# A change to a kernel

A Trainium2 kernel in Tile. Each change is traced through the code before it is run; then its result is given, and at the end why.

## The inputs

From the reference program:

~~~python
D_MODEL = 1024
BATCH = 1
SEQ = 1024
DEPTH = 1
GRID_W = 64
CTX_LEN = 256
N_MIXERS = 2
M_HEADS = 4
M_DV = D_MODEL // M_HEADS
M_DK = M_DV // 2
M_CHUNK = 128
M_PROJ = 2 * M_HEADS * M_DK + 2 * M_HEADS * M_DV + 4 * M_HEADS
F_GROUPS = 8
F_GROUP_DIM = D_MODEL // F_GROUPS
FFN_DIM = 2816
CONV_W = 3
EPS = 1e-6
kernel_name = "hybrid_mlstm_fourier_dit_block"
_drawn_inputs = setup_inputs
def setup_inputs(seed: int = 0) -> dict:
    key = jax.random.key(seed)
    ks = jax.random.split(key, 24)
    D, F = D_MODEL, FFN_DIM
    NA = (DEPTH + N_MIXERS - 1) // N_MIXERS
    NB = DEPTH // N_MIXERS
    nrm = jax.random.normal
    x = nrm(ks[0], (BATCH, SEQ, D), jnp.float32)
    c = nrm(ks[1], (BATCH, D), jnp.float32)
    ctx = nrm(ks[2], (BATCH, CTX_LEN, D), jnp.float32)
    c_ctx = nrm(ks[3], (D,), jnp.float32)
    ada_w = nrm(ks[4], (DEPTH, D, 6 * D), jnp.float32) * D ** -0.5
    ada_b = 0.02 * nrm(ks[5], (DEPTH, 6 * D), jnp.float32)
    pre_mix_g = 1.0 + 0.05 * nrm(ks[6], (DEPTH, D), jnp.float32)
    post_mix_g = 1.0 + 0.05 * nrm(ks[7], (DEPTH, D), jnp.float32)
    pre_ffn_g = 1.0 + 0.05 * nrm(ks[8], (DEPTH, D), jnp.float32)
    post_ffn_g = 1.0 + 0.05 * nrm(ks[9], (DEPTH, D), jnp.float32)
    ffn_up_w = nrm(ks[10], (DEPTH, D, 2 * F), jnp.float32) * D ** -0.5
    ffn_conv_w = nrm(ks[11], (DEPTH, CONV_W, F), jnp.float32) * CONV_W ** -0.5
    ffn_conv_b = 0.02 * nrm(ks[12], (DEPTH, F), jnp.float32)
    ffn_down_w = nrm(ks[13], (DEPTH, F, D), jnp.float32) * F ** -0.5
    m_in_w = nrm(ks[14], (NA, D, M_PROJ), jnp.float32) * D ** -0.5
    lin_b = 0.02 * nrm(ks[15], (NA, M_PROJ - 4 * M_HEADS), jnp.float32)
    f_base = jnp.linspace(3.0, 6.0, M_HEADS, dtype=jnp.float32)
    gn = 0.1 * nrm(ks[16], (NA, 4, M_HEADS), jnp.float32)
    gate_b = gn + jnp.stack([jnp.zeros_like(f_base), f_base, jnp.zeros_like(f_base), f_base])[None]
    m_in_b = jnp.concatenate([lin_b, gate_b.reshape(NA, 4 * M_HEADS)], axis=-1)
    m_norm_g = 1.0 + 0.05 * nrm(ks[17], (NA, M_HEADS * M_DV), jnp.float32)
    m_out_w = nrm(ks[18], (NA, M_HEADS * M_DV, D), jnp.float32) * (M_HEADS * M_DV) ** -0.5
    f_out_w = nrm(ks[19], (NB, D, D), jnp.float32) * D ** -0.5
    f_out_b = 0.02 * nrm(ks[20], (NB, D), jnp.float32)
    return {"x": x, "c": c, "ctx": ctx, "c_ctx": c_ctx,
            "ada_w": ada_w, "ada_b": ada_b,
            "pre_mix_g": pre_mix_g, "post_mix_g": post_mix_g,
            "pre_ffn_g": pre_ffn_g, "post_ffn_g": post_ffn_g,
            "ffn_up_w": ffn_up_w, "ffn_conv_w": ffn_conv_w, "ffn_conv_b": ffn_conv_b,
            "ffn_down_w": ffn_down_w,
            "m_in_w": m_in_w, "m_in_b": m_in_b, "m_norm_g": m_norm_g, "m_out_w": m_out_w,
            "f_out_w": f_out_w, "f_out_b": f_out_b}
def setup_inputs(seed=0):
    import zlib
    import numpy as np
    out = dict(_drawn_inputs(seed))
    spreads = {}
    factors = {'ffn_conv_b': 7.751}
    for name, (base, spread) in spreads.items():
        noise = np.random.default_rng([zlib.crc32(name.encode()), seed]).standard_normal(out[name].shape)
        drawn = base * np.exp(spread * noise) if base else spread * noise
        out[name] = __import__('jax').numpy.asarray(drawn.astype(out[name].dtype))
    for name, factor in factors.items():
        out[name] = (out[name] * factor).astype(out[name].dtype)
    return out
~~~

## The kernel

This version passes the check below. Parts that the changes do not touch are left out, as marked.

~~~python
from contextlib import ExitStack
import concourse.bass as bass
import concourse.tile as tile
from concourse import bass_utils, mybir
from concourse.masks import make_identity
from concourse._compat import with_exitstack
F32 = mybir.dt.float32
F32R = mybir.dt.float32r
AF = mybir.ActivationFunctionType
ALU = mybir.AluOpType
AX = mybir.AxisListType
P = 128
D = 1024
T = 1024
TC = 256
H = 4
DK = 128
DV = 256
VA = DV + 2
F = 2816
KT = D // P
NF = F // P
NCH = T // P
NJ = NCH + 2
GW = 64
EPS = 1e-6
NEG = -1.0e30
U_Q, U_K, U_O = 0, 4, 8
U_V = 16
U_OUT = U_V + 6
U_UP = U_OUT + 8
U_DN = U_UP + 2 * NF
N_UNITS = U_DN + NF
C_ADAB = 0
C_QB, C_KB, C_OB = 48, 52, 56
C_NG = 64
C_PREMIX, C_POSTMIX, C_PREFFN, C_POSTFFN = 72, 80, 88, 96
C_CW = 104
C_CB = C_CW + 3 * NF
N_COLS = C_CB + NF
@with_exitstack
def kernel_body(
# ... lines 43 to 53 stand in the diff
):
# ... lines 55 to 61 stand in the diff
    PS = psum.tile([P, 8, 512], F32, name="PS")
    O_QKV = (0, 4884)
    O_CB = O_QKV[1] + 4884
# ... lines 65 to 77 stand in the diff
    make_identity(nc, ident)
    ones = const.tile([P, 1], F32, name="ones")
    dve.memset(ones, 1.0)
    mhalf = const.tile([P, 4], F32, name="mhalf")
    dve.memset(mhalf, -0.5)
    cols = const.tile([P, N_COLS], F32, name="cols")
    nc.sync.dma_start(cols, cols_in)
    mask = const.tile([P, 2, P], F32, name="mask")
    dve.memset(mask, 0.0)
    pool.affine_select(mask[:, 0], mask[:, 0], pattern=[[1, P]], compare_op=ALU.is_ge,
                       fill=NEG, base=0, channel_multiplier=-1)
    pool.affine_select(mask[:, 1], mask[:, 1], pattern=[[-1, P]], compare_op=ALU.is_ge,
                       fill=NEG, base=0, channel_multiplier=1)
    qkb = const.tile([P, 4], F32, name="qkb")
    KS = DK ** -0.5
    dve.tensor_scalar(qkb, cols[:, C_KB:C_KB + 4], KS, None, op0=ALU.mult)
    A1 = const.tile([P, 2, KT], F32, name="A1")
    B1 = const.tile([P, 2, KT], F32, name="B1")
    A2 = const.tile([P, KT], F32, name="A2")
    B2 = const.tile([P, KT], F32, name="B2")
# ... lines 98 to 124 stand in the diff
        pe.matmul(o, lh, rl, start=False, stop=False)
        pe.matmul(o, ll, rh, start=False, stop=last)
    def mtile_k(bank, un, kt, t0, n, first, last):
        hi, lo = un
        mm3(PS[:, bank, :n],
            (hi[:, kt * P:(kt + 1) * P], lo[:, kt * P:(kt + 1) * P]),
            (xT(kt, 0, t0, n), xT(kt, 1, t0, n)), first, last)
    def q_ap(h, t0, n):
        o = O_QKV[h % 2]
        return a(o + t0, n)
    def k_ap(h, t0, n):
        o = O_QKV[h % 2] + 1024
        return a(o + t0, n)
    def v_ap(h):
        o = O_QKV[h % 2] + 2304
        return a(o, NJ * VA).rearrange("p (c v) -> p c v", v=VA)
    def evac_q(h, bank, t0, n):
# ... lines 142 to 169 stand in the diff
        s = accs[:, 0:1] if which == 0 else accs[:, 2:3]
        t = accs[:, 1:2] if which == 0 else accs[:, 3:4]
        ada_unit(2 * kt, which, s)
        ada_unit(2 * kt + 1, which, t)
        dve.scalar_tensor_tensor(s, s, cols[:, C_ADAB + 2 * kt:C_ADAB + 2 * kt + 1], ones,
# ... lines 175 to 206 stand in the diff
        return acc_i[0]
    B_TR, B_S, B_NUM, B_DC = 3, 4, 5, 7
    GT = const.tile([P, NJ, 16], F32, name="GT")
# ... lines 210 to 216 stand in the diff
    def v_chunk(h, vu, n, c):
        bank = acc_bank()
        for kt in range(KT):
            (hi, lo), o = vu[kt]
            mm3(PS[:, bank, :n],
                (xT(kt, 0, c * P, P), xT(kt, 1, c * P, P)),
                (hi[:, o:o + n], lo[:, o:o + n]), kt == 0, kt == KT - 1)
        dve.tensor_tensor(v_ap(h)[:, c, 0:DV], PS[:, bank, :DV], vb[:, :DV], op=ALU.add)
        if h == 0:
            j = c - 8 if c >= 8 else c + 2
            dve.tensor_tensor(GT[:, j], PS[:, bank, DV:272], vb[:, DV:272], op=ALU.add)
    def load_vb(h):
        nc.sync.dma_start(vb[:, :DV], vbias_in[:, h * DV:(h + 1) * DV].broadcast_to([P, DV]))
# ... lines 230 to 248 stand in the diff
            if not rest:
                return
            u = rest.pop(0)
            i = u - 16
            ada_unit(u, 0, accs[:, 4 + i:5 + i])
            if not rest:
                b = cols[:, C_ADAB + 16:C_ADAB + 48]
                r = accs[:, 4:36]
                dve.tensor_tensor(r, r, b, op=ALU.add)
                dve.tensor_copy(B2, accs[:, 4:12])
                dve.scalar_tensor_tensor(A2, accs[:, 12:20], 1.0, cols[:, C_PREFFN:C_PREFFN + KT],
# ... lines 260 to 275 stand in the diff
    a_t = const.tile([P, P], F32, name="a_t")
    def g4(t):
        return t.rearrange("p (d r) -> p d r", d=2)[:, :, :40].rearrange("p d (h j) -> p d h j", h=4)
    gtmp = [O_BC + i * P for i in range(14)]
    cum = a(gtmp[0], 2 * P).rearrange("p (d t) -> p d t", d=2)
    dve.tensor_scalar(cum, mask, 1.0, None, op0=ALU.add)
    dve.tensor_scalar(cum, cum, 0.0, None, op0=ALU.max)
    LI, FF, E1, LF, BB, ML, MM, CMR, CMT, Z1, Z2 = [a(o, P) for o in gtmp[2:13]]
    for t in (LI, FF, u_t):
        dve.memset(t, 0.0)
    for t, o in ((LI, 0), (FF, 4)):
        g = g4(t)
        dve.tensor_copy(g[:, 0], GT[:, :, o:o + 4].rearrange("p j h -> p h j"))
        dve.tensor_copy(g[:, 1, :, 0:2], GT[:, 1::-1, 8 + o:12 + o].rearrange("p j h -> p h j"))
        dve.tensor_copy(g[:, 1, :, 2:], GT[:, 9:1:-1, 8 + o:12 + o].rearrange("p j h -> p h j"))
    dve.scalar_tensor_tensor(E1, FF, -1.0, FF, op0=ALU.mult, op1=ALU.min)
    act.activation(E1, E1, AF.Exp)
    act.activation(E1, E1, AF.Ln, bias=1.0)
    dve.scalar_tensor_tensor(LF, FF, 0.0, E1, op0=ALU.min, op1=ALU.subtract)
    gb = PS[:, B_TR]
    for d in range(2):
        pe.matmul(gb[:, d * 64:(d + 1) * 64], cum[:, d], LF[:, d * 64:(d + 1) * 64], start=True, stop=True)
    pe.matmul(gb[:, 128:256], ones.broadcast_to([P, P]), LF, start=True, stop=True)
    dve.tensor_copy(BB, gb[:, 0:128])
    dve.tensor_copy(Z1, gb[:, 128:256])
    dve.tensor_tensor(u_t, LI, BB, op=ALU.subtract)
    pe.transpose(gb[:, 0:128], u_t, ident)
# ... lines 303 to 309 left out
    pe.transpose(gb[:, 0:128], CMR, ident)
    pe.matmul(gb[:, 128:256], cml.broadcast_to([P, P]), ident, start=True, stop=True)
    dve.tensor_copy(CMT, gb[:, 0:128])
    dve.tensor_copy(E1, gb[:, 128:256])
    dve.tensor_scalar(g4(E1)[:, :, :, 0], g4(E1)[:, :, :, 0], 0.0, None, op0=ALU.max)
    dve.memset(LF, 0.0)
    dve.memset(g4(LF)[:, :, :, 0], NEG)
    dve.tensor_copy(g4(LF)[:, 0, :, 1:], g4(Z1)[:, 0, :, :9])
    dve.tensor_copy(g4(LF)[:, 1, :, 1:], g4(Z1)[:, 1, :, :9])
    dve.tensor_tensor_scan(ML, LF, E1, 0.0, op0=ALU.add, op1=ALU.max)
    dve.memset(MM, 0.0)
    for d in range(2):
        dve.tensor_tensor(g4(MM)[:, d, :, 1:], g4(ML)[:, d, :, :9], g4(Z1)[:, d, :, :9], op=ALU.add)
    dve.tensor_tensor(a_t, MM, ML, op=ALU.subtract)
    dve.tensor_tensor(ws_t, u_t, ML, op=ALU.subtract)
    dve.tensor_tensor(CMT, CMT, MM, op=ALU.max)
    dve.tensor_tensor(Z1, MM, CMT, op=ALU.subtract)
    dve.scalar_tensor_tensor(fl_t, BB, -1.0, CMT, op0=ALU.mult, op1=ALU.subtract)
    act.activation(a_t, a_t, AF.Exp)
    act.activation(ws_t, ws_t, AF.Exp)
    act.activation(fl_t, fl_t, AF.Exp)
    act.activation(Z1, Z1, AF.Exp)
    pe.transpose(gb[:, 0:128], CMT, ident)
    pe.transpose(gb[:, 128:256], Z1, ident)
    mw = a(O_BC + 2048, 2 * P)
# ... lines 335 to 343 stand in the diff
            c = j + 8 if j < 2 else j - 2
        else:
            c = 9 - j
        ctr[0] += 1
        kp = wk(1024 + (ctr[0] % 3) * P, P)
        col = 64 * d + 10 * h + j
        pe.transpose(PS[:, B_TR, :P], k_ap(h, c * P, P), ident)
        act.activation(kp, PS[:, B_TR, :P], AF.Copy, scale=ws_t[:, col:col + 1])
        pe.matmul(PS[:, B_DC, :257], kp, v_ap(h)[:, c, :257], start=True, stop=True)
        if src is None:
            dve.tensor_copy(dst, PS[:, B_DC, :257])
        else:
            dve.scalar_tensor_tensor(dst, src, a_t[:, col:col + 1], PS[:, B_DC, :257],
                                     op0=ALU.mult, op1=ALU.add)
    def cb(i):
        return a(O_CB + i * VA, 257)
    def cf(i):
        return a(O_CF + (i % 2) * VA, 257)
    bci = [0]
    def mlstm(h):
        bc = []
        for half in range(2):
            o = O_BC + (bci[0] % 2) * 2048
            bci[0] += 1
            t = a(o, 2048).rearrange("p (d j m t) -> p d j m t", d=2, j=4, m=2)
            bc.append(t)
        def load_bc(half):
            t = bc[half]
            for d in range(2):
                j0 = (2 + 4 * half) if d == 0 else (6 - 4 * half)
                r0 = 64 * d + 10 * h + j0
# ... lines 375 to 386 stand in the diff
        for j in range(2, 9):
            i = 9 - j
            state_step(h, 1, j, cb(i), cb(i - 1))
        state_step(h, 0, 0, None, cf(0))
        state_step(h, 0, 1, cf(0), cf(1))
        load_bc(1)
        for i in range(NCH):
            half, sl = i // 4, i % 4
            t = bc[half]
            slots = (sl, 3 - sl)
            cst = (cf(i + 1), cb(i))
            E = wk((i % 2) * 512, 256).rearrange("p (d t) -> p d t", d=2)
            sT = wk((i % 2) * 512 + 256, 256).rearrange("p (d t) -> p d t", d=2)
            colj = (10 * h + 2 + i, 64 + 10 * h + 9 - i)
            pe.matmul(PS[:, B_S, :P], k_ap(h, i * P, P), q_ap(h, i * P, P), start=True, stop=True)
            for d in range(2):
                act.activation(E[:, d], t[:, d, slots[d], 0], AF.Exp, bias=u_t[:, colj[d]:colj[d] + 1])
            dve.tensor_tensor(sT, E, PS[:, B_S:B_S + 1, :P].broadcast_to([P, 2, P]), op=ALU.mult)
            for d in range(2):
                pe.matmul(PS[:, B_NUM + d, :257], t[:, d, slots[d], 1], cst[d], start=True, stop=False)
            for d in range(2):
                pe.matmul(PS[:, B_NUM + d, :257], sT[:, d], v_ap(h)[:, i, :257], start=False, stop=True)
            if i < NCH - 1:
                state_step(h, 0, 2 + i, cf(i + 1), cf(i))
            den = PS[:, B_NUM:B_NUM + 2, 256]
            r = st[:, 32 + 4 * (i % 2):34 + 4 * (i % 2)]
            step = colj[1] - colj[0]
# ... lines 414 to 463 stand in the diff
        for c in range(2):
            for j in range(4):
                ct = 4 * c + j
# ... lines 467 to 569 stand in the diff
        return aTs[f][:, lo]
    pair = [0]
    def ffn_up(f):
        bg = (pair[0] % 4) * 2
        pair[0] += 1
        for s, b in ((0, bg), (1, bg + 1)):
            hi, lo = unit(w[U_UP + 2 * f + s])
            for kt in range(KT):
                mm3(PS[:, b], (hi[:, kt * P:(kt + 1) * P], lo[:, kt * P:(kt + 1) * P]),
                    (x2(kt, 0), x2(kt, 1)), kt == 0, kt == KT - 1)
        gc = FB[:, f % 2]
        cw = [cols[:, C_CW + t * NF + f:C_CW + t * NF + f + 1] for t in range(3)]
        act.activation(gc, PS[:, bg], AF.Identity, scale=cw[1], bias=cols[:, C_CB + f:C_CB + f + 1])
        g3 = PS[:, bg].rearrange("p (r t) -> p r t", t=GW)
        c3 = gc.rearrange("p (r t) -> p r t", t=GW)
        dve.scalar_tensor_tensor(c3[:, :, 1:], g3[:, :, :GW - 1], cw[0], c3[:, :, 1:], op0=ALU.mult, op1=ALU.add)
        dve.scalar_tensor_tensor(c3[:, :, :GW - 1], g3[:, :, 1:], cw[2], c3[:, :, :GW - 1], op0=ALU.mult, op1=ALU.add)
        act.activation(gc, gc, AF.Silu)
        af = FB[:, 2 + f % 2]
        dve.tensor_tensor(af, gc, PS[:, bg + 1], op=ALU.mult)
        split(aT(f, 0), aT(f, 1), af)
    for half in range(2):
# ... lines 592 to 608 stand in the diff
    wi = g["m_in_w"][0]
    bi = g["m_in_b"][0]
    def col(v):
        return v.reshape(-1, P).T
    def mt(m):
        return m.reshape(KT, P, P).transpose(1, 0, 2).reshape(P, KT * P)
    units = []
    for base, n in ((0, 4), (512, 4), (2048, 8)):
        for i in range(n):
            units.append(mt(wi[:, base + i * P:base + (i + 1) * P]))
    for h in range(1, H):
        for hf in range(2):
            m = wi[hf * 512:(hf + 1) * 512, 1024 + h * DV:1024 + (h + 1) * DV]
            units.append(m.reshape(4, P, DV).transpose(1, 0, 2).reshape(P, 1024))
    def ku(m):
        return m.reshape(2, P, 512).transpose(1, 0, 2).reshape(P, 1024)
    wo = g["m_out_w"][0]
    for ch in range(2):
        for k in range(4):
            units.append(ku(wo[k * 256:(k + 1) * 256, ch * 512:(ch + 1) * 512]))
    up = g["ffn_up_w"][0]
    for f in range(NF):
        units.append(mt(up[:, F + f * P:F + (f + 1) * P]))
        units.append(mt(up[:, f * P:(f + 1) * P]))
    dn = g["ffn_down_w"][0]
    for ch in range(2):
# ... lines 635 to 640 stand in the diff
    for i, (k0, k1) in enumerate(((0, 3), (3, 6), (6, 8))):
        wv0[i, :, :(k1 - k0) * 272] = wv[k0:k1].transpose(1, 0, 2).reshape(P, -1)
    aw = g["ada_w"][0].T.reshape(6, KT, P, D)
    ab = g["ada_b"][0].reshape(6, KT, P)
    order = []
    for kt in range(KT):
        order += [(1, kt), (0, kt)]
    for part in (3, 4, 2, 5):
        order += [(part, kt) for kt in range(KT)]
    ada = np.stack([aw[p_, k] for p_, k in order])
    adab = np.stack([ab[p_, k] for p_, k in order], axis=1)
    cw = g["ffn_conv_w"][0]
    cols = np.concatenate(
        [adab, col(bi[0:512]), col(bi[512:1024]), col(bi[2048:3072]), col(g["m_norm_g"][0]),
         col(g["pre_mix_g"][0]), col(g["post_mix_g"][0]), col(g["pre_ffn_g"][0]), col(g["post_ffn_g"][0]),
# ... lines 656 to 666 stand in the diff
    import concourse.tile as _tile
    from concourse import mybir as _mybir
    from concourse.bass_utils import run_bass_kernel_spmd as _run
    packed = _pack(inputs)
    nc = _bacc.Bacc("TRN2", target_bir_lowering=False, num_devices=1)
    arrays, args = {}, []
    for name in _ARGS:
        v = _np.ascontiguousarray(packed[name])
        arrays[f"in_{name}_dram"] = v
        args.append(nc.dram_tensor(f"in_{name}_dram", v.shape, _mybir.dt.from_np(v.dtype), kind="ExternalInput").ap())
    args.append(nc.dram_tensor("out_0_dram", (T, D), F32, kind="ExternalOutput").ap())
    with _tile.TileContext(nc) as tc:
        kernel_body(tc, *args)
    r = _run(nc, [arrays], core_ids=[0])
    got = r.results[0]["out_0_dram"]
    return got.reshape(1, T, D)
~~~

## The check

Each version is built for the chip and then run in the instruction-level simulator with its race detector on. The run must end, and the outputs must be finite and agree with the reference within bounds. A version can fail by a data race, a semaphore race, a deadlock, NaN or inf, wrong values, a read of memory that it has not written, or a refusal by the build. The simulator fills memory that was never written with NaN and refuses most reads of bytes that still belong to an earlier tile. Tile gives a tile its slot at its first write; tiles of one tag take their slots in the order in which the code first writes them, while other ready work may be reordered; a deadlock over slots is found when the kernel is built.

## Change 1, to the kernel above

~~~diff
--- before.py
+++ after.py
@@ -43,11 +43,15 @@
     ctx: ExitStack,
     tc: tile.TileContext,
     x: bass.AP,
+    x_perm: bass.AP,
+    xT_in: bass.AP,
     ctx_in: bass.AP,
+    ctxT_in: bass.AP,
     crow: bass.AP,
     ada: bass.AP,
     cols_in: bass.AP,
     vbias_in: bass.AP,
+    wp0: bass.AP,
     wv0: bass.AP,
     w: bass.AP,
     out: bass.AP,
@@ -55,7 +59,7 @@
     nc = tc.nc
     pe, act, dve, pool = nc.tensor, nc.scalar, nc.vector, nc.gpsimd
     const = ctx.enter_context(tc.tile_pool(name="const", bufs=1))
-    wraw = ctx.enter_context(tc.tile_pool(name="wraw", bufs=4))
+    wraw = ctx.enter_context(tc.tile_pool(name="wraw", bufs=3))
     whl = ctx.enter_context(tc.tile_pool(name="whl", bufs=3))
     psum = ctx.enter_context(tc.tile_pool(name="psum", bufs=1, space=bass.MemoryType.PSUM))
     dram = ctx.enter_context(tc.tile_pool(name="dram", bufs=1, space=bass.MemoryType.DRAM))
@@ -65,13 +69,14 @@
     O_CF = O_CB + NCH * VA
     O_BC = O_CF + 2 * VA
     O_WK = O_BC + 2 * 2048
-    N_MIX = O_WK + 3328
+    N_MIX = O_WK + 4736
     mixer = ExitStack()
-    xpool = ExitStack()
+    left = ExitStack()
     MIX = mixer.enter_context(
         tc.tile_pool(name="mix", bufs=1, side="right", reuse_waits="tile")).tile([P, N_MIX], F32, name="MIX")
-    XT = xpool.enter_context(
-        tc.tile_pool(name="xt", bufs=1, side="left", reuse_waits="tile")).tile([P, KT * 2560], F32R, name="XT")
+    lpool = left.enter_context(tc.tile_pool(name="lpool", bufs=1, side="left", reuse_waits="tile"))
+    XT = [lpool.tile([P, KT, 2, 512], F32R, name=f"XT{i}", tag=f"half{i}") for i in range(2)]
+    XTC = lpool.tile([P, KT, 2, 256], F32R, name="XTC", tag="ctx")
     def a(off, n):
         return MIX[:, off:off + n]
     ident = const.tile([P, P], F32, name="ident")
@@ -98,27 +103,29 @@
     G12 = const.tile([P, 2, KT], F32, name="G12")
     accs = const.tile([P, 64], F32, name="accs")
     st = const.tile([P, 64], F32, name="st")
-    hsp = dram.tile([T, D], F32, name="hsp")
+    hsp = dram.tile([2, D, 512], F32, name="hsp")
     osp = dram.tile([KT, 2, P, 512], F32, name="osp")
-    x1sp = dram.tile([T, D], F32, name="x1sp")
+    x1sp = dram.tile([2, 4, P, D], F32, name="x1sp")
+    x2sp = dram.tile([2, D, 512], F32, name="x2sp")
     mwsp = dram.tile([P, 2 * P], F32, name="mwsp")
     def load_raw(src, n=1024):
         raw = wraw.tile([P, 1024], F32, name="raw")
         nc.sync.dma_start(raw[:, :n], src)
         return raw
-    def unit(src, n=1024):
+    def unit(src, n=1024, eng=dve):
         raw = load_raw(src, n)
         hi = whl.tile([P, 1024], F32R, name="whi")
         lo = whl.tile([P, 1024], F32R, name="wlo")
         act.copy(hi[:, :n], raw[:, :n])
-        dve.tensor_tensor(lo[:, :n], raw[:, :n], hi.bitcast(F32)[:, :n], op=ALU.subtract)
+        eng.tensor_tensor(lo[:, :n], raw[:, :n], hi.bitcast(F32)[:, :n], op=ALU.subtract)
         return hi, lo
     def xT(kt, lo, t0, n):
-        o = kt * 2560 + lo * 1280 + t0
-        return XT[:, o:o + n]
-    def split(dst_hi, dst_lo, src):
+        if t0 >= T:
+            return XTC[:, kt, lo, t0 - T:t0 - T + n]
+        return XT[t0 // 512][:, kt, lo, t0 % 512:t0 % 512 + n]
+    def split(dst_hi, dst_lo, src, eng=dve):
         act.copy(dst_hi, src)
-        dve.tensor_tensor(dst_lo, src, dst_hi.bitcast(F32), op=ALU.subtract)
+        eng.tensor_tensor(dst_lo, src, dst_hi.bitcast(F32), op=ALU.subtract)
     def mm3(o, lhs, rhs, first, last):
         (lh, ll), (rh, rl) = lhs, rhs
         pe.matmul(o, lh, rh, start=first, stop=False)
@@ -142,28 +149,45 @@
         act.activation(q_ap(h, t0, n), PS[:, bank, :n], AF.Identity, bias=cols[:, C_QB + h:C_QB + h + 1])
     def evac_k(h, bank, t0, n):
         act.activation(k_ap(h, t0, n), PS[:, bank, :n], AF.Identity, bias=qkb[:, h:h + 1], scale=KS)
-    O_SILX = O_WK + 2304
+    O_V0 = O_QKV[0] + 2304
     O_V1 = O_QKV[1] + 2304
-    O_SILC = O_V1 + 1024
-    O_XN = O_CB
-    sil = [a(O_SILX, 1024), a(O_SILC, 1024)]
+    sil = [a(O_WK + 3712, 1024), a(O_V1, 1024)]
+    RS = a(O_WK, T + TC)
+    crow_sb = [a(O_QKV[0] + i * 1024, 1024)[0:1] for i in range(2)]
+    onesrow = const.tile([1, P], F32, name="onesrow")
+    dve.memset(onesrow, 1.0)
     for i in range(2):
-        nc.sync.dma_start(sil[i], crow[i:i + 1].broadcast_to([P, 1024]))
-    for i in range(2):
-        act.activation(sil[i], sil[i], AF.Silu)
-    def xn(i):
-        return a(O_XN + i * 1024, 1024)
+        nc.sync.dma_start(crow_sb[i], crow[i:i + 1])
+        act.activation(crow_sb[i], crow_sb[i], AF.Silu)
+    def bcast_sil(i, bank):
+        for c in range(2):
+            sl = slice(c * 512, (c + 1) * 512)
+            pe.matmul(PS[:, bank + c], onesrow, crow_sb[i][:, sl], start=True, stop=True)
+            act.copy(sil[i][:, sl], PS[:, bank + c])
+    bcast_sil(0, 4)
+    bcast_sil(1, 4)
     def rstd_of(dst, ssum, n, width=1):
         dve.tensor_scalar(dst, ssum, 1.0 / n, EPS, op0=ALU.mult, op1=ALU.add)
         pool.tensor_tensor(dst, dst, mhalf[:, :width], op=ALU.pow)
-    junk_p = O_V1
-    def norm_tile(slot, src, s):
-        nc.sync.dma_start(xn(slot), src)
-        act.activation(a(junk_p, 1024), xn(slot), AF.Square, accum_out=st[:, s:s + 1])
-        rstd_of(st[:, s:s + 1], st[:, s:s + 1], D)
-        dve.tensor_scalar(xn(slot), xn(slot), st[:, s:s + 1], None, op0=ALU.mult)
+    def stat(i, src):
+        xs = a(x_slots[i], 1024)
+        nc.sync.dma_start(xs, src)
+        act.activation(xs, xs, AF.Square, accum_out=st[:, i:i + 1])
+        rstd_of(st[:, i:i + 1], st[:, i:i + 1], D)
+    def stat_rows(s0, n, bank):
+        for i in range(n):
+            pe.matmul(PS[:, bank, i * P:(i + 1) * P], st[:, s0 + i:s0 + i + 1].broadcast_to([P, P]), ident,
+                      start=True, stop=True)
+        act.copy(RS[:, s0 * P:(s0 + n) * P], PS[:, bank, :n * P])
+    ada_i = [0]
+    ada_slots = []
     def ada_unit(u, which, dst):
-        raw = load_raw(ada[u])
+        if ada_slots:
+            ada_i[0] += 1
+            raw = a(ada_slots[ada_i[0] % len(ada_slots)], 1024)
+            nc.sync.dma_start(raw, ada[u])
+        else:
+            raw = load_raw(ada[u])
         dve.scalar_tensor_tensor(raw, raw, 1.0, sil[which], op0=ALU.mult, op1=ALU.mult,
                                  accum_out=dst)
     def ada_mix(kt, which):
@@ -175,32 +199,46 @@
                                  op0=ALU.add, op1=ALU.add)
         dve.tensor_tensor(A1[:, which, kt:kt + 1], s, cols[:, C_PREMIX + kt:C_PREMIX + kt + 1], op=ALU.mult)
         dve.tensor_tensor(B1[:, which, kt:kt + 1], t, cols[:, C_ADAB + 2 * kt + 1:C_ADAB + 2 * kt + 2], op=ALU.add)
-    for i in range(NCH):
-        norm_tile(i, x[i * P:(i + 1) * P, :], i)
-    def make_xT(kt, which, half, bank, tmp):
-        n, t0, base = (512, half * 512, half * 4) if which == 0 else (256, 1024, 0)
-        for j in range(n // P):
-            pe.transpose(PS[:, bank, j * P:(j + 1) * P], xn(base + j)[:, kt * P:(kt + 1) * P], ident)
-        tm = a(tmp, n)
-        act.activation(tm, PS[:, bank, :n], AF.Identity, scale=A1[:, which, kt:kt + 1], bias=B1[:, which, kt:kt + 1])
-        split(xT(kt, 0, t0, n), xT(kt, 1, t0, n), tm)
-    first_units = []
+    xs_i = [0]
+    def make_xT(kt, which, t0, n, src, slots):
+        xs_i[0] += 1
+        xt = a(slots[xs_i[0] % len(slots)], n)
+        nc.sync.dma_start(xt, src)
+        dve.scalar_tensor_tensor(xt, xt, A1[:, which, kt:kt + 1], RS[:, t0:t0 + n], op0=ALU.mult, op1=ALU.mult)
+        tm = a(O_WK + T + TC + (xs_i[0] % 2) * 512, n)
+        act.activation(tm, xt, AF.Identity, bias=B1[:, which, kt:kt + 1])
+        split(xT(kt, 0, t0, n), xT(kt, 1, t0, n), tm, pool)
+    oi = [0]
+    def evac_o(ft, off=3712):
+        def f(bank, t0, n):
+            oi[0] += 1
+            ob = a(O_WK + off + (oi[0] % 2) * 512, 512)
+            act.activation(ob.rearrange("p (q c r) -> p c q r", q=4, c=4),
+                           PS[:, bank].rearrange("p (c q r) -> p c q r", c=4, q=4),
+                           AF.Identity, bias=cols[:, C_OB + ft:C_OB + ft + 1])
+            act.dma_start(osp[ft, t0 // 512], ob)
+        return f
+    x_slots = [O_CB, O_CB + 1024, O_WK + 2688, O_WK + 1408,
+               O_CB, O_CB + 1024, O_BC, O_BC + 1024, O_BC + 2048, O_BC + 3072]
+    ada_slots[:] = [O_BC, O_BC + 1024, O_BC + 2048, O_BC + 3072]
+    ada_mix(0, 0)
+    for i in range(4):
+        stat(i, x[i * P:(i + 1) * P, :])
+    stat_rows(0, 4, 7)
     for kt in range(KT):
-        ada_mix(kt, 0)
-        if kt < 3:
-            first_units.append(unit(w[(U_Q, U_K, U_Q + 1)[kt]]))
-        for half in range(2):
-            make_xT(kt, 0, half, 6 + half, O_V1 + half * 512)
-        if kt < 2:
-            continue
-        for kk in ([0, 1, 2] if kt == 2 else [kt]):
-            for ui in range(3):
-                for half in range(2):
-                    mtile_k(2 * ui + half, first_units[ui], kk, half * 512, 512, kk == 0, kk == KT - 1)
-    for half in range(2):
-        evac_q(0, half, half * 512, 512)
-        evac_k(0, 2 + half, half * 512, 512)
-        evac_q(1, 4 + half, half * 512, 512)
+        if kt:
+            ada_mix(kt, 0)
+        make_xT(kt, 0, 0, 512, xT_in[kt, :, 0:512], [O_V0 + i * 512 for i in range(3)])
+        hi, lo = unit(wp0[kt])
+        for m in range(8):
+            mm3(PS[:, m], (hi[:, m * P:(m + 1) * P], lo[:, m * P:(m + 1) * P]),
+                (xT(kt, 0, 0, 512), xT(kt, 1, 0, 512)), kt == 0, kt == KT - 1)
+    evac_q(0, 0, 0, 512)
+    evac_k(0, 1, 0, 512)
+    evac_q(1, 2, 0, 512)
+    evac_k(1, 3, 0, 512)
+    for m in range(4):
+        evac_o(m, 2688)(4 + m, 0, 512)
     acc_i = [0]
     def acc_bank():
         acc_i[0] = (acc_i[0] + 1) % 3
@@ -210,7 +248,7 @@
     vb = const.tile([P, 272], F32, name="vb")
     def v_units(h):
         if h == 0:
-            us = [unit(wv0[0][:, :816], 816), unit(wv0[1][:, :816], 816), unit(wv0[2][:, :544], 544)]
+            us = [unit(wv0[0][:, :816], 816), unit(wv0[1][:, :816], 816, pool), unit(wv0[2][:, :544], 544, pool)]
             return [(us[kt // 3], (kt % 3) * 272) for kt in range(KT)], 272
         us = [unit(w[U_V + 2 * (h - 1)]), unit(w[U_V + 2 * (h - 1) + 1])]
         return [(us[kt // 4], (kt % 4) * 256) for kt in range(KT)], 256
@@ -230,19 +268,6 @@
         if h == 0:
             nc.sync.dma_start(vb[:, DV:272], vbias_in[:, D:D + 16].broadcast_to([P, 16]))
         dve.memset(v_ap(h)[:, :, DV:VA], 1.0)
-    load_vb(0)
-    vu0, nv0 = v_units(0)
-    for c in range(4):
-        v_chunk(0, vu0, nv0, c)
-    for i in range(2):
-        norm_tile(i, ctx_in[i * P:(i + 1) * P, :], 8 + i)
-    for c in range(4, NCH):
-        v_chunk(0, vu0, nv0, c)
-    for kt in range(KT):
-        ada_mix(kt, 1)
-        make_xT(kt, 1, 0, 6 + kt % 2, O_V1 + (kt % 2) * 512)
-    for c in (8, 9):
-        v_chunk(0, vu0, nv0, c)
     rest = list(range(16, 48))
     def ada_rest(n):
         for _ in range(n):
@@ -260,16 +285,47 @@
                                          op0=ALU.add, op1=ALU.mult)
                 dve.tensor_tensor(G12[:, 0], accs[:, 20:28], cols[:, C_POSTMIX:C_POSTMIX + KT], op=ALU.mult)
                 dve.tensor_tensor(G12[:, 1], accs[:, 28:36], cols[:, C_POSTFFN:C_POSTFFN + KT], op=ALU.mult)
-    def mtile(idx, evac, blocks):
-        un = unit(w[idx])
+    def mtile(idx, evac, blocks, eng=dve):
+        un = unit(w[idx], 1024, eng)
         for t0, n in blocks:
             bank = acc_bank()
             for kt in range(KT):
                 mtile_k(bank, un, kt, t0, n, kt == 0, kt == KT - 1)
             evac(bank, t0, n)
     LAT = [(0, 512), (512, 512)]
+    LAT0 = [(0, 512)]
+    LAT1 = [(512, 512)]
+    YT, HS = [], []
     CTX = [(1024, 256)]
-    mtile(U_K, lambda b, t0, n: evac_k(0, b, t0, n), CTX)
+    load_vb(0)
+    vu0, nv0 = v_units(0)
+    for i in range(4, 8):
+        stat(i, x[i * P:(i + 1) * P, :])
+    for c in range(4):
+        v_chunk(0, vu0, nv0, c)
+    stat_rows(4, 4, B_TR)
+    v1_slots = [O_V1 + 1024 + i * 512 for i in range(3)]
+    for kt in range(KT):
+        make_xT(kt, 0, 512, 512, xT_in[kt, :, 512:1024], v1_slots)
+    mtile(U_O + 4, evac_o(4, 2688), LAT0, pool)
+    for i in range(2):
+        stat(8 + i, ctx_in[i * P:(i + 1) * P, :])
+    for c in range(4, NCH):
+        v_chunk(0, vu0, nv0, c)
+    stat_rows(8, 2, B_TR)
+    mtile(U_Q, lambda b, t0, n: evac_q(0, b, t0, n), LAT1, pool)
+    mtile(U_O + 5, evac_o(5, 2688), LAT0, pool)
+    for kt in range(KT):
+        if kt >= 4 and kt - 4 < 2:
+            f = [6, 7][kt - 4]
+            mtile(U_O + f, evac_o(f, 2688), LAT0, pool)
+        ada_mix(kt, 1)
+        make_xT(kt, 1, 1024, 256, ctxT_in[kt], v1_slots)
+    vu0, nv0 = v_units(0)
+    for c in (8, 9):
+        v_chunk(0, vu0, nv0, c)
+    mtile(U_K, lambda b, t0, n: evac_k(0, b, t0, n), LAT1 + CTX, pool)
+    ada_slots.clear()
     u_t = const.tile([P, P], F32, name="u_t")
     ws_t = const.tile([P, P], F32, name="ws_t")
     fl_t = const.tile([P, P], F32, name="fl_t")
@@ -335,9 +391,12 @@
     dve.tensor_scalar(mw[:, 0:128], gb[:, 0:128], -1.0, None, op0=ALU.mult)
     dve.tensor_copy(mw[:, 128:256], gb[:, 128:256])
     pool.dma_start(mwsp, mw)
-    hss = const.tile([P, NCH, H], F32, name="hss")
+    hss = const.tile([P, H, NCH], F32, name="hss")
     def wk(o, n):
         return a(O_WK + o, n)
+    def hbuf(g):
+        return wk(1408 + (g % 5) * 256, 256)
+    HT = wk(2688, 1024).rearrange("p (b c r) -> p b c r", b=8, c=4)
     ctr = [0]
     def state_step(h, d, j, src, dst):
         if d == 0:
@@ -375,12 +434,12 @@
                 src = mwsp[r0:r0 + 4].rearrange("(o r) m -> o (r m)", o=1).broadcast_to([P, 1024])
                 nc.sync.dma_start(t[:, d].rearrange("p j m t -> p (j m t)"), src)
             for d in range(2):
-                pool.tensor_tensor(t[:, d, :, 0], t[:, d, :, 0],
+                dve.tensor_tensor(t[:, d, :, 0], t[:, d, :, 0],
                                    mask[:, d:d + 1].broadcast_to([P, 4, P]), op=ALU.add)
                 qv = q_ap(h, half * 512, 512).rearrange("p (c t) -> p c t", c=4)
                 if d == 1:
                     qv = qv[:, ::-1]
-                pool.tensor_tensor(t[:, d, :, 1], t[:, d, :, 1], qv, op=ALU.mult)
+                dve.tensor_tensor(t[:, d, :, 1], t[:, d, :, 1], qv, op=ALU.mult)
         load_bc(0)
         state_step(h, 1, 0, None, cf(0))
         state_step(h, 1, 1, cf(0), cb(7))
@@ -414,50 +473,65 @@
             dve.tensor_tensor(r, den, fl_t[:, colj[0]:colj[1] + 1:step], op=ALU.max)
             dve.scalar_tensor_tensor(r, den, -1.0, r, op0=ALU.mult, op1=ALU.max)
             dve.reciprocal(r, r)
-            hb = wk(1408 + (i % 3) * 256, 256)
+            hb = hbuf(h * NCH + i)
             act.activation(hb, PS[:, B_NUM, :256], AF.Copy, scale=r[:, 0:1])
             dve.scalar_tensor_tensor(hb, PS[:, B_NUM + 1, :256], r[:, 1:2], hb, op0=ALU.mult, op1=ALU.add)
-            act.activation(E.rearrange("p d t -> p (d t)"), hb, AF.Square, accum_out=hss[:, i, h:h + 1])
-            pool.dma_start(hsp[i * P:(i + 1) * P, h * DV:(h + 1) * DV], hb)
-    oi = [0]
-    def evac_o(ft):
-        def f(bank, t0, n):
-            oi[0] += 1
-            ob = wk(2304 + (oi[0] % 2) * 512, 512)
-            act.activation(ob, PS[:, bank], AF.Identity, bias=cols[:, C_OB + ft:C_OB + ft + 1])
-            pool.dma_start(osp[ft, t0 // 512], ob)
-        return f
+            act.activation(E.rearrange("p d t -> p (d t)"), hb, AF.Square, accum_out=hss[:, h, i:i + 1])
+            if sl == 3:
+                s = hss[:, h, i - 3:i + 1]
+                rstd_of(s, s, DV, 4)
+                for c in range(4):
+                    hb = hbuf(h * NCH + i - 3 + c)
+                    dve.tensor_scalar(hb, hb, s[:, c:c + 1], None, op0=ALU.mult)
+                    dve.transpose(HT[:, :, c], hb)
+            if sl == 3:
+                for q in range(4):
+                    dst = hsp[half, h * DV:(h + 1) * DV, q * P:(q + 1) * P]
+                    act.dma_start(dst.rearrange("(b f) t -> f b t", f=32),
+                                   HT[q * 32:(q + 1) * 32].rearrange("p b c r -> p b (c r)"))
     def proj(h):
         if h > 1:
             mtile(U_Q + h, lambda b, t0, n: evac_q(h, b, t0, n), LAT)
-            ada_rest(2)
-        mtile(U_K + h, lambda b, t0, n: evac_k(h, b, t0, n), LAT + CTX)
-        ada_rest(8)
+        else:
+            mtile(U_Q + h, lambda b, t0, n: evac_q(h, b, t0, n), LAT1)
+        ada_rest(2 if h > 1 else 0)
+        mtile(U_K + h, lambda b, t0, n: evac_k(h, b, t0, n), (LAT if h > 1 else LAT1) + CTX)
+        ada_rest(2)
         load_vb(h)
         vu, nv = v_units(h)
         for c in range(10):
             v_chunk(h, vu, nv, c)
-            ada_rest(3)
+            ada_rest(1)
     for h in range(H):
         mlstm(h)
         if h < H - 1:
             proj(h + 1)
         else:
+            YT.append(lpool.tile([P, KT, 2, 512], F32R, name="YT0", tag="half0"))
+            HS.append(lpool.tile([P, 2, 2, 2, 512], F32, name="HS", tag="ctx"))
             for ft in range(KT):
-                mtile(U_O + ft, evac_o(ft), LAT)
+                mtile(U_O + ft, evac_o(ft), LAT1)
+    def yT(half, ft, lo):
+        return YT[half][:, ft, lo]
+    def make_yT(half):
+        for f2 in range(KT // 2):
+            hn, sg = HS[0][:, f2 % 2, 0], HS[0][:, f2 % 2, 1]
+            nc.sync.dma_start(hn, hsp[half, f2 * 256:(f2 + 1) * 256].rearrange("(e p) t -> p e t", p=P))
+            nc.sync.dma_start(sg, osp[2 * f2:2 * f2 + 2, half].rearrange("e p t -> p e t"))
+            act.activation(sg, sg, AF.Sigmoid)
+            for e in range(2):
+                ft = 2 * f2 + e
+                dve.scalar_tensor_tensor(hn[:, e], hn[:, e], cols[:, C_NG + ft:C_NG + ft + 1], sg[:, e],
+                                         op0=ALU.mult, op1=ALU.mult)
+                split(yT(half, ft, 0), yT(half, ft, 1), hn[:, e])
+    make_yT(0)
+    YT.append(lpool.tile([P, KT, 2, 512], F32R, name="YT1", tag="half1"))
     mixer.close()
-    xpool.close()
-    mout = ExitStack()
-    ypool = mout.enter_context(tc.tile_pool(name="ypool", bufs=1, side="left", reuse_waits="tile"))
-    YT = ypool.tile([P, 2 * KT * 1024], F32R, name="YT")
-    HN = ypool.tile([P, 4, 512], F32, name="HN")
-    SG = ypool.tile([P, 2, 512], F32, name="SG")
-    YF = ypool.tile([P, 2, 512], F32, name="YF")
-    G1 = ypool.tile([P, D], F32, name="G1")
     fpool = ctx.enter_context(tc.tile_pool(name="fpool", bufs=1, side="right", reuse_waits="tile"))
     YB = fpool.tile([P, 4, D], F32, name="YB")
     XL = fpool.tile([P, 2, D], F32, name="XL")
     FB = fpool.tile([P, 4, 512], F32, name="FB")
+    G1 = fpool.tile([P, D], F32, name="G1")
     G2 = fpool.tile([P, D], F32, name="G2")
     X2 = fpool.tile([P, KT * 1024], F32R, name="X2")
     for g, o in ((0, G1), (1, G2)):
@@ -467,103 +541,84 @@
                 pe.matmul(PS[:, 4 + c, j * P:(j + 1) * P], G12[:, g, ct:ct + 1].broadcast_to([P, P]), ident,
                           start=True, stop=True)
             act.copy(o[:, c * 512:(c + 1) * 512], PS[:, 4 + c])
-    def yT(half, ft, lo):
-        o = half * 8192 + ft * 1024 + lo * 512
-        return YT[:, o:o + 512]
     def yb(i):
         return YB[:, i]
-    hrs = const.tile([P, NCH, H], F32, name="hrs")
-    sg_i = [0]
-    def make_yT(half):
-        for q in range(4):
-            i = half * 4 + q
-            rstd_of(hrs[:, i], hss[:, i], DV, 4)
-        for fh in range(2):
-            tiles = []
-            for q in range(4):
-                i = half * 4 + q
-                t = HN[:, q]
-                nc.sync.dma_start(t, hsp[i * P:(i + 1) * P, fh * 512:(fh + 1) * 512])
-                for hh in range(2):
-                    h = fh * 2 + hh
-                    dve.tensor_scalar(t[:, hh * DV:(hh + 1) * DV], t[:, hh * DV:(hh + 1) * DV],
-                                      hrs[:, i, h:h + 1], None, op0=ALU.mult)
-                tiles.append(t)
-            for f4 in range(4):
-                ft = fh * 4 + f4
-                sg_i[0] += 1
-                sg = SG[:, sg_i[0] % 2]
-                nc.sync.dma_start(sg, osp[ft, half])
-                act.activation(sg, sg, AF.Sigmoid)
-                bank = 4 + sg_i[0] % 4
+    def out_gemm(units, nk, lhs, ss, grow, finish, last=False):
+        nu = nk // 2
+        def block(un, k0, q, ch):
+            hi, lo = un
+            for kk in range(2):
+                k = k0 + kk
+                mm3(PS[:, 4 * ch + q], (lhs(k, 0)[:, q * P:(q + 1) * P], lhs(k, 1)[:, q * P:(q + 1) * P]),
+                    (hi[:, kk * 512:(kk + 1) * 512], lo[:, kk * 512:(kk + 1) * 512]), k == 0, k == nk - 1)
+        for ch in range(2):
+            tail = 3 if (last and ch == 1) else 0
+            for u in range(nu - tail):
+                un = unit(w[units + ch * nu + u])
                 for q in range(4):
-                    pe.transpose(PS[:, bank, q * P:(q + 1) * P], tiles[q][:, f4 * P:(f4 + 1) * P], ident)
-                yf = YF[:, sg_i[0] % 2]
-                dve.scalar_tensor_tensor(yf, PS[:, bank], cols[:, C_NG + ft:C_NG + ft + 1], sg,
-                                         op0=ALU.mult, op1=ALU.mult)
-                split(yT(half, ft, 0), yT(half, ft, 1), yf)
-    def out_gemm(units, nk, kper, lhs, ss, after):
-        for ch in range(2):
-            for k0 in range(0, nk, kper):
-                hi, lo = unit(w[units + (ch * nk + k0) // kper])
-                for kk in range(kper):
-                    k = k0 + kk
-                    for q in range(4):
-                        mm3(PS[:, 4 * ch + q],
-                            (lhs(k, 0)[:, q * P:(q + 1) * P], lhs(k, 1)[:, q * P:(q + 1) * P]),
-                            (hi[:, kk * 512:(kk + 1) * 512], lo[:, kk * 512:(kk + 1) * 512]),
-                            k == 0, k == nk - 1)
+                    block(un, 2 * u, q, ch)
+            if tail:
+                uns = [unit(w[units + ch * nu + u]) for u in range(nu - tail, nu)]
+                for q in range(4):
+                    for i, un in enumerate(uns):
+                        block(un, 2 * (nu - tail + i), q, ch)
+                    finish(q)
+            elif ch == 1:
+                for q in range(4):
+                    finish(q)
             if ch == 0:
                 for q in range(4):
                     act.activation(yb(q)[:, 512:], PS[:, q], AF.Square, accum_out=ss[:, q:q + 1])
-                    dve.tensor_copy(yb(q)[:, :512], PS[:, q])
-            after(ch)
-    def post_norm(ss, grow, res, finish):
-        for q in range(4):
-            xl = XL[:, q % 2]
-            nc.sync.dma_start(xl, res(q))
-            act.activation(yb(q)[:, 512:], PS[:, 4 + q], AF.Square, accum_out=ss[:, 4 + q:5 + q])
-            s = ss[:, q:q + 1]
-            dve.tensor_tensor(s, s, ss[:, 4 + q:5 + q], op=ALU.add)
-            rstd_of(s, s, D)
-            dve.scalar_tensor_tensor(yb(q)[:, 512:], PS[:, 4 + q], s, grow[:, 512:], op0=ALU.mult, op1=ALU.mult)
-            dve.scalar_tensor_tensor(yb(q)[:, :512], yb(q)[:, :512], s, grow[:, :512], op0=ALU.mult, op1=ALU.mult)
-            dve.tensor_tensor(yb(q), yb(q), xl, op=ALU.add)
-            finish(q)
+                    dve.tensor_scalar(ss[:, q:q + 1], ss[:, q:q + 1], D * EPS, None, op0=ALU.add)
+                    dve.tensor_tensor(yb(q)[:, :512], PS[:, q], grow[:, :512], op=ALU.mult)
+    def post_norm(q, ss, grow, res):
+        xl = XL[:, q % 2]
+        res(xl)
+        act.activation(yb(q)[:, 512:], PS[:, 4 + q], AF.Square, accum_out=ss[:, 4 + q:5 + q])
+        s = ss[:, 4 + q:5 + q]
+        dve.tensor_scalar(s, s, ss[:, q:q + 1], 1.0 / D, op0=ALU.add, op1=ALU.mult)
+        pool.tensor_tensor(s, s, mhalf[:, 0:1], op=ALU.pow)
+        dve.scalar_tensor_tensor(yb(q)[:, 512:], PS[:, 4 + q], s, grow[:, 512:], op0=ALU.mult, op1=ALU.mult)
+        dve.scalar_tensor_tensor(yb(q)[:, :512], yb(q)[:, :512], s, xl[:, :512], op0=ALU.mult, op1=ALU.add)
+        dve.tensor_tensor(yb(q)[:, 512:], yb(q)[:, 512:], xl[:, 512:], op=ALU.add)
     ss_m = const.tile([P, 8], F32, name="ss_m")
     rs2 = const.tile([P, NCH], F32, name="rs2")
     def x2(kt, lo):
         o = kt * 1024 + lo * 512
         return X2[:, o:o + 512]
-    def scale_rows(q, i):
-        dve.tensor_scalar(yb(q), yb(q), rs2[:, i:i + 1], None, op0=ALU.mult)
-    def make_xT2():
-        for kt in range(KT):
-            bank = 4 + kt % 4
-            for q in range(4):
-                pe.transpose(PS[:, bank, q * P:(q + 1) * P], yb(q)[:, kt * P:(kt + 1) * P], ident)
-            tm = FB[:, kt % 2]
-            act.activation(tm, PS[:, bank], AF.Identity, scale=A2[:, kt:kt + 1], bias=B2[:, kt:kt + 1])
-            split(x2(kt, 0), x2(kt, 1), tm)
+    def make_xT2(half):
+        for k2 in range(KT // 2):
+            t = FB[:, 2 * (k2 % 2):2 * (k2 % 2) + 2]
+            nc.sync.dma_start(t, x2sp[half, k2 * 256:(k2 + 1) * 256].rearrange("(e p) t -> p e t", p=P))
+            for e in range(2):
+                kt = 2 * k2 + e
+                act.activation(t[:, e], t[:, e], AF.Identity, scale=A2[:, kt:kt + 1], bias=B2[:, kt:kt + 1])
+                split(x2(kt, 0), x2(kt, 1), t[:, e], pool if half == 0 else dve)
+    stage = []
     def mixer_out(half):
         def finish(q):
+            if not stage:
+                stage.append(lpool.tile([P, 32, 4, 32], F32, name="TS", tag="half0"))
+            TS = stage[0]
+            post_norm(q, ss_m, G1, lambda t: nc.sync.dma_start(t, x_perm[half, q]))
             i = half * 4 + q
-            pool.dma_start(x1sp[i * P:(i + 1) * P], yb(q))
-            act.activation(FB[:, 2:4].rearrange("p a b -> p (a b)"), yb(q), AF.Square, accum_out=rs2[:, i:i + 1])
+            pool.dma_start(x1sp[half, q], yb(q))
+            xn = HS[0][:, q % 2].rearrange("p a b t -> p (a b t)")[:, :1024]
+            act.activation(xn, yb(q), AF.Square, accum_out=rs2[:, i:i + 1])
             rstd_of(rs2[:, i:i + 1], rs2[:, i:i + 1], D)
-            if half == 0:
-                scale_rows(q, i)
-        def after(ch):
-            if ch == 1:
-                post_norm(ss_m, G1, lambda q: x[(half * 4 + q) * P:(half * 4 + q + 1) * P], finish)
-                if half == 0:
-                    make_xT2()
-        out_gemm(U_OUT, KT, 2, lambda k, lo: yT(half, k, lo), ss_m, after)
-    make_yT(0)
+            act.activation(xn, yb(q), AF.Copy, scale=rs2[:, i:i + 1])
+            dve.transpose(TS[:, :, q], xn)
+            if q == 3:
+                for c in range(4):
+                    dst = x2sp[half, :, c * P:(c + 1) * P]
+                    act.dma_start(dst.rearrange("(b f) t -> f b t", f=32),
+                                  TS[c * 32:(c + 1) * 32].rearrange("p b q r -> p b (q r)"))
+        out_gemm(U_OUT, KT, lambda k, lo: yT(half, k, lo), ss_m, G1, finish)
     make_yT(1)
     mixer_out(0)
+    make_xT2(0)
     mixer_out(1)
-    mout.close()
+    left.close()
     apool = ctx.enter_context(tc.tile_pool(name="apool", bufs=1, side="left", reuse_waits="tile"))
     aTs = [apool.tile([P, 2, 512], F32R, name=f"aT{f}") for f in range(NF)]
     def aT(f, lo):
@@ -592,17 +647,15 @@
         for f in range(NF):
             ffn_up(f)
         if half == 0:
-            for q in range(4):
-                nc.sync.dma_start(yb(q), x1sp[(4 + q) * P:(5 + q) * P])
-                scale_rows(q, 4 + q)
-            make_xT2()
+            make_xT2(1)
         def finish(q, half=half):
             i = half * 4 + q
+            def res(t):
+                for k in range(4):
+                    nc.sync.dma_start(t[k * 32:(k + 1) * 32], x1sp[half, k, q * 32:(q + 1) * 32])
+            post_norm(q, ss_m, G2, res)
             pool.dma_start(out[i * P:(i + 1) * P], yb(q))
-        def after(ch, half=half, finish=finish):
-            if ch == 1:
-                post_norm(ss_m, G2, lambda q: x1sp[(half * 4 + q) * P:(half * 4 + q + 1) * P], finish)
-        out_gemm(U_DN, NF, 2, aT, ss_m, after)
+        out_gemm(U_DN, NF, aT, ss_m, G2, finish, last=half == 1)
 def _pack(inp):
     import numpy as np
     g = {k: np.asarray(v) for k, v in inp.items()}
@@ -635,6 +688,8 @@
         for k in range(NF // 2):
             units.append(ku(dn[k * 256:(k + 1) * 256, ch * 512:(ch + 1) * 512]))
     w = np.stack(units)
+    wp0 = np.concatenate([wi[:, 0:128], wi[:, 512:640], wi[:, 128:256], wi[:, 640:768], wi[:, 2048:2560]],
+                         axis=1).reshape(KT, P, 1024)
     wv = np.concatenate([wi[:, 1024:1024 + DV], wi[:, 3072:3088]], axis=1)
     wv = wv.reshape(KT, P, 272)
     wv0 = np.zeros((3, P, 816), np.float32)
@@ -656,11 +711,14 @@
          col(cw[0]), col(cw[1]), col(cw[2]), col(g["ffn_conv_b"][0])], axis=1)
     vbias = np.concatenate([bi[1024:2048], bi[3072:3088]])[None]
     return {
-        "x": g["x"][0], "ctx_in": g["ctx"][0],
+        "x": g["x"][0],
+        "x_perm": g["x"][0].reshape(2, 4, 4, 32, D).transpose(0, 2, 1, 3, 4).reshape(2, 4, P, D),
+        "xT_in": g["x"][0].T.reshape(KT, P, T),
+        "ctx_in": g["ctx"][0], "ctxT_in": g["ctx"][0].T.reshape(KT, P, TC),
         "crow": np.stack([g["c"][0], g["c_ctx"]]),
-        "ada": ada, "cols_in": cols, "vbias_in": vbias, "wv0": wv0, "w": w,
+        "ada": ada, "cols_in": cols, "vbias_in": vbias, "wp0": wp0, "wv0": wv0, "w": w,
     }
-_ARGS = ["x", "ctx_in", "crow", "ada", "cols_in", "vbias_in", "wv0", "w"]
+_ARGS = ["x", "x_perm", "xT_in", "ctx_in", "ctxT_in", "crow", "ada", "cols_in", "vbias_in", "wp0", "wv0", "w"]
 def kernel(**inputs):
     import numpy as _np
     import concourse.bacc as _bacc
~~~

### Trace

1. The hunks in the diff's order.
 - Signature: adds `x_perm`, `xT_in`, `ctxT_in`, `wp0`.
 - Pools: `wraw` goes from 4 to 3 buffers, and `whl` stays at 3 (a context line). `N_MIX` grows by 1408 columns.
 - `XT` becomes two `half0`/`half1` tiles plus `XTC` (tag `ctx`) in `lpool`. The DRAM scratch is reshaped and `x2sp` is added.
 - `unit` and `split` take an engine argument.
 - The `sil` rows are broadcast through banks 4 and 5. `stat`, `stat_rows` and `RS` replace `norm_tile`.
 - `make_xT` loads pre-transposed inputs. The first projection uses all 8 banks with `wp0`.
 - The V chunks of head 0 are interleaved with `mtile` calls for `U_O + 4`, `U_Q`, `U_O + 5`, `U_O + 6` and `U_O + 7`.
 - `mlstm` normalises and transposes into `HT`, then stores to `hsp`. `make_yT` and the mixer's `out_gemm` and `post_norm` follow a permuted token order; `make_xT2` and the FFN tail read `x2sp` and `x1sp` back in natural order.
 - `_pack` and `_ARGS` add the new arrays.

2. Early scratch in `MIX`. `RS` holds `O_WK+0..1280`, the `tm` buffers 1280..2304, `evac_o(…, 2688)` 2688..3712 and `sil[0]` 3712..4736, which ends exactly at `N_MIX`. Does a `stat` slot damage live data? `O_WK+1408` spans 1408..2432 and overlaps `tm`, but stat 3 precedes the first `make_xT`, and accesses through the one `MIX` tile are ordered. `sil[1]` is `O_V1..+1024`, and `v1_slots` end at 2560 of 2580 columns. Closed.

3. `sil[0]` must survive until `ada_rest` ends. The calls give 12 units in `proj(1)`, 14 in `proj(2)` and the remaining 6 of 32 in `proj(3)`. The default `evac_o` offset 3712 is used only after that, in the final `LAT1` loop. It survives.

4. Statistics rows. `stat_rows` multiplies a broadcast `st` column with `ident`, so `out[m,n] = st[n]`. `RS` receives columns 0..511, 512..1023 and 1024..1279 for `s0` = 0, 4 and 8, each before the `make_xT` that reads it. The values are right.

5. First projection. `wp0` is ordered q0, k0, q1, k1, o0..o3, and the banks m = 0..7 are evacuated in that order. Later `U_Q` on `LAT1` completes q0, `U_K` on `LAT1 + CTX` completes k0, and `proj(1)` completes q1 and k1. All eight O units get `LAT0` early and `LAT1` late. Coverage is complete.

6. Slots of `whl` now. `unit` takes one `whi` and one `wlo` per call, and each tag has 3 slots. `vu0, nv0 = v_units(0)` runs `us = [unit(wv0[0]…), unit(wv0[1]…), unit(wv0[2]…)]`, so it fills all three. Every `v_chunk(0, vu0, nv0, c)` loops `kt` from 0 to 7 through `us[kt // 3]`, so each chunk reads all three.
 The text then runs chunks 0..3, next `mtile(U_O + 4, evac_o(4, 2688), LAT0, pool)`, and only afterwards `for c in range(4, NCH): v_chunk(0, vu0, nv0, c)` with the same `vu0`. The `unit` inside `mtile` asks for a fourth `whi`. No slot is free before chunk 7 has read the units, because a tile is released after all its accessors.

7. Could reordering save it, with chunks 4..7 running ahead of that `mtile`? The accumulator banks decide. `acc_bank` is `(acc_i + 1) % 3` from 0:
 - chunks 0..3 take banks 1, 2, 0, 1;
 - `mtile(U_O + 4)` has one block and takes bank 2;
 - chunks 4, 5, 6, 7 take banks 0, 1, 2, 0.
 Chunk 6 starts a group in bank 2 of the `PS` tile, so its first matmul must follow the matmuls of `mtile` and the `act.activation` in `evac_o` that reads `PS[:, bank]`. Those matmuls need the new `hi` and `lo`. They wait for a slot of `whi`, which waits for chunks 6 and 7. The cycle is closed: `act.copy(hi…)` → `mtile` matmuls → evacuation of bank 2 → chunk 6 → release of `us[0..2]` → `act.copy(hi…)`.

8. Is any of the three units freed early, or fetched again for chunks 4..7? The second `vu0, nv0 = v_units(0)` stands after the context loop and serves only `for c in (8, 9)`. For chunks 4..7 the old tiles are still named. The tag's first writes also keep code order, so no later unit can substitute. The suspicion stands: the build has no schedule that frees the slot.

9. The remaining `whl` uses. `mtile(U_Q…)` and `mtile(U_O + 5…)` come after chunk 7, where the old units are dead. `proj` holds two V units, and `ada_rest` there takes only `wraw`. The `tail = 3` path in `out_gemm` holds exactly three, and no `unit` call sits between its blocks. These close.

10. The permuted order. `dve.transpose` works on 32×32 blocks, as the Trainium skill's VectorE page states. Hence `HT[32q+f, b, c, r]` holds chunk c, token 32q+r, feature 32b+f, and `hsp` gets position `q*128 + c*32 + r`. `evac_o` writes `(q c r)`, and `x_perm` is reshaped the same way. In `mixer_out`, `TS[32c+f, b, q, r]` returns to natural order, and `res` in the FFN reads `x1sp[half, k, q*32:(q+1)*32]` into rows `k*32`. Consistent.

11. The norm and the left pool. `ss` plus `D * EPS`, plus the second half, times `1/D`, gives mean + EPS before the `pow`. `YT0` follows `XT[0]`'s last reads in `proj(3)`, and `TS` follows `YT0`'s last matmul, since `finish` runs after all blocks when `last` is false. `HS` follows `XTC` with the same 16 KiB. No second cycle appears here.

12. Weighing. The addressing and value changes hold where traced. The certain fault is the `mtile(U_O + 4…)` placed between chunks 3 and 4, while three live V units fill the three `whl` slots and bank 2 ties chunk 6 behind that `mtile`. It holds on every schedule, and a slot deadlock is met when the kernel is built, before any value exists. The forecast is a deadlock.

Verdict before the run: it deadlocks (chance of passing: 4 in 100).

### Result

The version deadlocked.

~~~text
DeadlockException: Deadlock detected!
Tile whi_686 (needed by I-688, InstTensorCopy from kernel.py::119) is waiting for a slot of tag 'whi' (without tag= or offset=, a tile's tag is its name) of pool 'whl' (bufs=3); all of that tag's slots are held by whi_503, whi_509, whi_515.
Tile raw_942 (needed by I-943, InstDMACopy from kernel.py::113) is waiting for a slot of tag 'raw' (without tag= or offset=, a tile's tag is its name) of pool 'wraw' (bufs=3); all of that tag's slots are held by raw_684, raw_831, raw_862.
Tile HS_3390 (needed by I-3648, InstDMACopy from kernel.py::520) is waiting for a slot of tag 'ctx' of pool 'lpool' (bufs=1); all of that tag's slots are held by XTC_79.
If the tiles on a line above must be live at the same time, raise bufs= for their tag or give some of them another tag.
  line 736, in kernel: with _tile.TileContext(nc) as tc:
~~~

## Trying a fix

Steps 6 to 8 found it: `whi_686` is the unit of `mtile(U_O + 4)`, and `whi_503`, `whi_509`, `whi_515` are the three V units. The `raw_942` and `HS_3390` lines follow from that stall. Chunks 4 to 7 need units fetched again.

~~~diff
--- before.py
+++ after.py
@@ -311,4 +311,5 @@
     for i in range(2):
         stat(8 + i, ctx_in[i * P:(i + 1) * P, :])
+    vu0, nv0 = v_units(0)
     for c in range(4, NCH):
         v_chunk(0, vu0, nv0, c)
~~~

The first V units now end with chunk 3, so the `mtile` gets its slot, and the refetched three follow it. The data and the `acc_bank` sequence are unchanged, and no memory is added; a fourth `whl` buffer would cost 8 KiB per partition in a nearly full SBUF. The remaining risk is a fault that the deadlock hid, in the permuted stores, the pool reuse or a race. The traced addressing held, so a pass is likelier than not. Chance of passing: 80 in 100.

The patched version passed the check.

The run confirms that the refetch removes the deadlock and that all later stages pass; the patched version was not run on a chip. It cures the fault and keeps `mtile(U_O + 4, …)` between the chunks. It gives up the reuse of the V units: `v_units(0)` is now called three times, so the three `wv0` loads and splits run once more. Moving that `mtile` after chunk 7 is another place to mend.

## Why change 1 failed

The deciding rule is that a tile frees its slot only after its last accessor, and that tiles of one tag are first written in code order. It comes from the way Tile gives out slots; the order on bank 2, read from `acc_bank`, then stops the later chunks from overtaking. Before the change no `unit` call stood between the first and the last `v_chunk(0, …)`, so three `whl` slots were enough.

On a chip. The build stops while the instructions are being ordered, so no program exists and nothing reaches a chip.

The trace in hindsight. The forecast was right. Steps 6 to 8 decided it and hold: no schedule freed a slot.

The `HS` wait on `XTC_79` does not contradict step 11. The patch leaves those tiles alone, and the patched version builds, so that wait was downstream of the stall. The failing version never ran, so the value checks of steps 4, 10 and 11 were not tested in it; the patched version's outputs agree with the reference, which bears them out as a whole. No second fault appeared.

To carry over. When a change puts another tile of a tag, such as a weight load, between uses of tiles of that tag that stay live, count the live tiles of that tag against `bufs`. Then check whether any dependence, such as a shared accumulator bank, stops the later uses from overtaking the work that needs the new tile.
